# A change to a kernel

A Trainium2 kernel in Tile. Each change is traced through the code before it is run; then its result is given, and at the end why.

## The inputs

From the reference program:

~~~python
D_MODEL = 2048
BATCH = 1
SEQ = 256
DEPTH = 2
ATTN_WIDTH = D_MODEL // 2
DIFF_HEAD_DIM = 64
DIFF_HEADS = ATTN_WIDTH // (2 * DIFF_HEAD_DIM)
S5_WIDTH = D_MODEL // 2
S5_GROUP = 16
S5_GROUPS = S5_WIDTH // S5_GROUP
S5_STATE = 64
IN_WIDTH = 3 * ATTN_WIDTH + S5_WIDTH
MIX_WIDTH = ATTN_WIDTH + S5_WIDTH
Q_BLOCK = 128
RWKV_HEAD = 64
RWKV_HEADS = D_MODEL // RWKV_HEAD
DECAY_LORA = 96
AAA_LORA = 96
GATE_LORA = 256
D_FF = -(-8 * D_MODEL // (3 * 256)) * 256
N_EVEN = (DEPTH + 1) // 2
N_ODD = DEPTH // 2
RMS_EPS = 1e-6
GN_EPS = 64e-5
F32 = jnp.float32
kernel_name = "hybrid_diffattn_s5_rwkv7_sandwich"
~~~

The reference program's inputs, by name, type and shape:

~~~text
x: float32 [1, 256, 2048]
norm_gains: float32 [2, 4, 2048]
ev_w_in: float32 [1, 2048, 4096]
ev_lambda_qk: float32 [1, 4, 64]
ev_attn_subln: float32 [1, 128]
ev_s5_lambda_re: float32 [1, 64, 64]
ev_s5_lambda_im: float32 [1, 64, 64]
ev_s5_log_dt: float32 [1, 64]
ev_s5_b_re: float32 [1, 64, 64, 16]
ev_s5_b_im: float32 [1, 64, 64, 16]
ev_s5_c_re: float32 [1, 64, 16, 64]
ev_s5_c_im: float32 [1, 64, 16, 64]
ev_s5_d: float32 [1, 64, 16]
ev_s5_w_glu: float32 [1, 1024, 1024]
ev_w_out: float32 [1, 2048, 2048]
od_mu: float32 [1, 6, 2048]
od_w_r: float32 [1, 2048, 2048]
od_w_k: float32 [1, 2048, 2048]
od_w_v: float32 [1, 2048, 2048]
od_w0: float32 [1, 2048]
od_w1: float32 [1, 2048, 96]
od_w2: float32 [1, 96, 2048]
od_a0: float32 [1, 2048]
od_a1: float32 [1, 2048, 96]
od_a2: float32 [1, 96, 2048]
od_g1: float32 [1, 2048, 256]
od_g2: float32 [1, 256, 2048]
od_k_k: float32 [1, 2048]
od_k_a: float32 [1, 2048]
od_r_k: float32 [1, 32, 64]
od_ln_w: float32 [1, 2048]
od_ln_b: float32 [1, 2048]
od_w_o: float32 [1, 2048, 2048]
ffn_w_gate: float32 [2, 2048, 5632]
ffn_w_up: float32 [2, 2048, 5632]
ffn_w_down: float32 [2, 5632, 2048]
~~~

## The kernel

This version passes the check below. Parts that the changes do not touch are left out, as marked.

~~~python
import math
from contextlib import ExitStack, contextmanager
import numpy as np
import concourse.bass as bass
import concourse.tile as tile
from concourse import mybir
F32 = mybir.dt.float32
F32R = mybir.dt.float32r
BF16 = mybir.dt.bfloat16
I32 = mybir.dt.int32
AF = mybir.ActivationFunctionType
ALU = mybir.AluOpType
PSUM = bass.MemoryType.PSUM
DRAM = bass.MemoryType.DRAM
P = 128
T = 256
DM = 2048
KD = DM // P
DFF = 5632
KF = DFF // P
CB = 8
NBLK = 6208
GP = 4
NG = 16 // GP
C = 64
NC_ = T // C
LC = 32
HP = 1000
# ... lines 29 to 43 left out
XP = 20000
# ... lines 45 to 47 left out
NW = DM // 512
NF = DFF // 512
LO, LW, LD = 10, 14, 12
TR = 6
PINNED = (mybir.EngineType.Activation, mybir.EngineType.DVE, mybir.EngineType.Pool)
# ... lines 53 to 117 left out
    at, off = {}, 0
    for n, a in parts:
        at[n] = (off, a.shape[1])
# ... lines 121 to 161 left out
def _pack_weights(order, i):
    w = {n: np.asarray(f(i), np.float32) for n, f in WEIGHTS.items()}
    out = np.zeros((NBLK // CB, P, CB, P), np.float32)
    for b, (n, k, m) in enumerate(order):
        s = w[n][k * P:(k + 1) * P, m * P:(m + 1) * P]
        out[b // CB, :s.shape[0], b % CB, :s.shape[1]] = s
    return out.reshape(NBLK // CB, P, CB * P)
class Prog:
    def __init__(self, ctx, tc, d, layouts, dbg=None, stop=99):
        self.tc, self.nc, self.d, self.lay = tc, tc.nc, d, layouts
        self.dbg_fn, self.stop = dbg, stop
        self.n = 0
        self.strict, self.xw = False, []
# ... lines 175 to 181 stand in the diff
        self.sp = E(tc.tile_pool(name="sp", bufs=2))
        self.psg = E(tc.tile_pool(name="psg", bufs=3, space=PSUM))
        self.psa = E(tc.tile_pool(name="psa", bufs=2, space=PSUM))
        self.psb = E(tc.tile_pool(name="psb", bufs=3, space=PSUM))
        self.dp = E(tc.tile_pool(name="dp", bufs=1, space=DRAM))
        self.order = []
        self.wcur = None
        with self.tc.high_priority(offset=50000):
# ... lines 190 to 212 left out
    def slot(self, tag, bufs, dt=F32, shape=None, pool=None):
        return (pool or self.pp).tile(shape or [P, 8, T], dt, tag=tag, name=self.nm(tag), bufs=bufs)
    def arr(self, tag, bufs, n, dt=F32, pool=None):
# ... lines 216 to 228 left out
    def tmp(self, tag, shape=None, dt=F32):
        shape = shape or [P, T]
        n = math.prod(shape[1:])
        tag = self.alias.get(tag, tag)
        bufs, kb = self.TMP[tag]
        assert n <= kb * 256, (tag, shape)
        return (self.sp if tag in ("n", "ts") else self.pp).tile(shape, dt, tag=tag, name=self.nm(tag), bufs=bufs)
    def pg(self):
        return self.psg.tile([P, 512], F32, tag="pg", name=self.nm("pg"))
    def pa(self):
        return self.psa.tile([P, 512], F32, tag="pa", name=self.nm("pa"))
    def pb(self):
        return self.psb.tile([P, 512], F32, tag="pb", name=self.nm("pb"))
    def mm(self, out, lhsT, rhs, start=True, stop=True):
        self.pe(self.nc.tensor.matmul(out, lhsT, rhs, start=start, stop=stop))
    def warm(self, n):
        if n:
            w, ps = self.ident.bitcast(BF16), self.pa()
            for _ in range(n):
                self.pe(self.nc.tensor.matmul(ps[:, :T], w[:, :P], w, start=True, stop=True))
    def pe(self, ins):
# ... lines 250 to 277 stand in the diff
                return [self.slot(*t, F32R, [P, CB * P]) for _ in range(2)]
# ... lines 279 to 285 stand in the diff
            nc.sync.dma_start(r, self.d["wst"][c])
            if raw:
                return (r,)
            if home is not None:
                h, l = self.home(home)
# ... lines 291 to 298 stand in the diff
        self.order.append((w, k, m))
        nc = self.nc
        if b % CB == 0:
            c = b // CB
            self.wcur = self.ahead.pop(c, None) or self.chunk_load(c, raw, pool=pool, home=home)
        assert len(self.wcur) == (1 if raw else 2)
        s = slice((b % CB) * P, (b % CB) * P + P)
        return tuple(t[:, s] for t in self.wcur)
    def blocks(self, w, k, m, n=4, pool=False, home=None):
        o = len(self.order) % CB * P
        assert o + n * P <= CB * P
        for i in range(n):
            self.block(w, k, m + i, pool=pool, home=home)
        return tuple(t[:, o:o + n * P] for t in self.wcur)
    def mmb(self, ps, w, k, m, zh, zl, start, stop):
        o = ps[:, :T]
        if zl is None:
# ... lines 316 to 321 left out
    def n_outer(self, w, m, zH, zL=None, ks=None, ps=None, mid=None):
        self.lab(w + str(m // 4))
        ps = self.pg() if ps is None else ps
        ks = list(ks if ks is not None else range(len(zH)))
# ... lines 326 to 330 left out
    def tile(self, w, m, zH, zL, ks=None):
        self.lab(w + str(m // 4))
        ps = self.pg()
        ks = list(ks if ks is not None else range(len(zH)))
# ... lines 335 to 339 left out
    def k_steps(self, wm, zH, zL=None, tags="gggaabbb"):
        pss = [getattr(self, "p" + tags[a])() for a in range(len(wm))]
# ... lines 342 to 347 left out
    def k_outer(self, wm, zH, zL=None):
        for pss in self.k_steps(wm, zH, zL):
            pass
        return pss
    def hi(self):
        return self.tc.high_priority(offset=HP)
    def split(self, h, l, src, scale=None, lag=False):
        nc = self.nc
        if scale is None:
            nc.scalar.copy(h, src)
        else:
            nc.scalar.activation(h, src, AF.Copy, scale=scale)
        def rest():
            if scale is None:
                nc.vector.tensor_tensor(l, src, h.bitcast(F32), op=ALU.subtract)
            else:
                nc.vector.scalar_tensor_tensor(l, src, scale, h.bitcast(F32), op0=ALU.mult, op1=ALU.subtract)
        if lag:
            return rest
        rest()
    def rms_bc(self, acc, eps=1e-6, half=False, col=None, warm=(0, 0, 0)):
        nc = self.nc
        ps = self.pb()
# ... lines 371 to 384 left out
        for f in sorted({1.0, half}, reverse=True) if half else []:
            R = self.tmp("n")
# ... lines 387 to 397 left out
    def rms(self, ss, eps=1e-6):
        v = self.nc.vector
        s, ms, r = (self.tmp("ts", [P, 1]) for _ in range(3))
        v.tensor_reduce(s, ss, axis=mybir.AxisListType.X, op=ALU.add)
# ... lines 402 to 404 left out
    def rms_two(self, ss, msx, eps=1e-6):
        v, gp = self.nc.vector, self.nc.gpsimd
        s = self.tmp("ts", [P, 3])
        ms, r0, a, b, r1 = (self.tmp("ts", [P, 1]) for _ in range(5))
        v.tensor_reduce(s, ss, axis=mybir.AxisListType.X, op=ALU.add)
# ... lines 410 to 417 left out
    def gain(self, l, j, k):
        o = (l * 4 + j) * 16 + k
        return self.gains[:, o:o + 1]
# ... lines 421 to 423 left out
        def add(self, src, last=False):
            p, nc = self.p, self.p.nc
            sq = p.tmp("n")
            nc.scalar.activation(sq, src, AF.Square)
            if self.cur and not last:
                nc.gpsimd.tensor_tensor(self.cur[0], self.cur[0], sq, op=ALU.add)
            else:
                self.cur.append(sq)
    def halves(self, slots):
        return [t.rearrange("p a b -> p (a b)") for t in slots]
    def load_x(self, src):
        x = self.halves([self.xslots() for _ in range(2)])
        for t in range(2):
            self.nc.sync.dma_start(x[t], src[t])
        return x
    def gain_row(self, l, j, c, n=512, tag="gr"):
        t = self.tmp(tag, [P, n])
        o = (3 * l + j - 1) * DM + c
        self.nc.sync.dma_start(t, self.d["cr"][:, o:o + n])
        return t
# ... lines 444 to 448 left out
    def wide(self, w, n, zH, zL, ks, pss, nb=4, hook=None, first=True, last=True):
        ks = list(ks)
        o = [ps[:, :nb * P] for ps in pss]
        for a, k in enumerate(ks):
            self.lab(w)
            W = self.blocks(w, k, n, nb)
# ... lines 455 to 459 left out
    def skew(self, w, zH, zL, steps, late, homes=(), post=None):
        held, homes = [], list(homes)
        def piece(t, a, W):
            k, n, o, f, e = steps[a]
            self.lab(w)
            self.wmm(o[t], zH[k], zL[k], W, t, f, e)
            if e and post:
                post(t, n // 4, o[t])
        for a, (k, n, *_) in enumerate(steps):
            keep = a >= len(steps) - late
            home = homes.pop(0) if keep and homes and len(self.order) % CB == 0 else None
            self.lab(w)
            W = self.blocks(w, k, n, home=home)
            piece(0, a, W)
            yield 2
            if keep:
                held.append((a, W))
            else:
                piece(1, a, W)
                yield 2
# ... lines 480 to 493 stand in the diff
    def run(self, steps):
        for _ in steps:
            pass
    class Out:
        def __init__(self, p, m, l, j, n=NW, xs=None):
            self.p, self.m, self.l, self.j, self.xs, self.g = p, m, l, j, xs, {}
            self.ss = [p.sp.tile([P, 3, n], F32, tag=f"ss{t}", name=p.nm("ss"), bufs=1) for t in range(2)]
# ... lines 501 to 507 stand in the diff
                self.g[i] = p.gain_row(self.l, self.j, i * 512)
            g = self.g[i]
            ss, m = self.ss[t][:, :, i:i + 1], self.m[t][:, cs]
            junk = lambda: p.tmp("j", [P, 512])
            xt = None
            if self.xs is not None:
                xt = p.tmp("xt", [P, 512])
                nc.sync.dma_start(xt, self.xs[t][:, cs])
            with p.hi():
                if part is not None:
# ... lines 518 to 527 stand in the diff
    def flip(self, ps, src):
        for i in range(src.shape[1] // P):
            self.pe(self.nc.tensor.transpose(ps[:, i * P:(i + 1) * P], src[:, i * P:(i + 1) * P], self.ident))
    def half(self, tiles, k, n, t):
        return tiles[k // 8][:, k % 8:k % 8 + n, t * P:(t + 1) * P]
    def dram(self, shape):
        n = self.nm("dr")
        return self.dp.tile(shape, F32, tag=n, name=n)
    def evac_scaled(self, out, ps, R):
        with self.hi():
            self.nc.vector.tensor_tensor(out, ps, R, op=ALU.mult)
# ... lines 539 to 572 left out
    def sincos(self, x, n):
# ... lines 574 to 580 left out
        rest = 2 * math.pi - c1
# ... lines 582 to 591 left out
        ps, pc = self.sm(n), self.sm(n)
# ... lines 593 to 598 left out
        v.scalar_tensor_tensor(s, ps, 1.0, q, op0=ALU.add, op1=ALU.mult)
# ... lines 600 to 606 left out
        for _ in range(2):
            s2, c2_, ss = self.sm(n), self.sm(n), self.sm(n)
# ... lines 609 to 633 left out
        return self.tc.high_priority(offset=MID)
    def even(self):
        nc, v, gp = self.nc, self.nc.vector, self.nc.gpsimd
        with self.phase("ev"):
# ... lines 638 to 646 left out
            zH, zL = self.arr("Z", 4, 16, F32R), self.arr("Z", 4, 16, F32R)
# ... lines 648 to 653 left out
            _, R, R8 = self.rms_bc(acc.cur, half=0.125, col=r2)
# ... lines 655 to 668 left out
            def s5():
                S = [S0, self.s5_tables(cf, 1)]
# ... lines 671 to 681 left out
            def att():
                for h in range(8):
                    yield from until(lambda: len(st["qk"]) > h and st["vn"] > h // 4)
                    yield LA0
                    yield from self.attn(ce, lam, h, *st["qk"][h], st["v"][:, :, h % 4 * P:h % 4 * P + P], mH[h], mL[h], st)
                    st["att"] += 1
            def main():
                qk = {}
                for w, h in SEQ:
                    if w == "u":
                        ps = yield from self.tile("in", 24 + h, zH, zL)
                        self.evac_scaled(u[h], ps, R)
                        st["u"] += 1
                    elif w == "q":
                        q, k = self.tmp("q"), self.tmp("q")
                        ps = yield from self.tile("in", h, zH, zL)
                        self.evac_scaled(q, ps, R8)
                        ps = yield from self.tile("in", 8 + h, zH, zL)
                        self.evac_scaled(k, ps, R)
                        st["qk"].append((q, k))
                    else:
                        yield from self.values((zH, zL), 4 + h, None, "in", r2, lambda: until(lambda: st["pv"] >= 4 * h), st)
# ... lines 704 to 715 stand in the diff
                yield from first(12, 2)
                for m in range(8):
                    ps = yield from self.tile("glu", m, yH, yL)
                    with self.hi():
                        t, yg, o = self.tmp("t"), self.tmp("t"), self.tmp("t")
                        gp.tensor_tensor(yg, yH[m].bitcast(F32), yL[m].bitcast(F32), op=ALU.add)
                        nc.scalar.activation(t, ps, AF.Tanh, scale=0.5)
                        v.scalar_tensor_tensor(o, t, 1.0, yg, op0=ALU.add, op1=ALU.mult)
                        self.split(gH[m], gL[m], o, 0.5)
                yield from first(14, 2)
# ... lines 726 to 738 stand in the diff
            n = 0
            for d in main():
                n += d
                for side in sides:
                    while side[0] <= n:
                        side[0] = n + next(side[1], 1e9)
# ... lines 745 to 747 left out
    def s5_setup(self, ce):
# ... lines 749 to 751 left out
        keep = self.slot("k", 1, shape=[P, 7, n])
        lr, phi, mag, sn, cs, fr, fi = (keep[:, i] for i in range(7))
# ... lines 754 to 763 left out
        v.tensor_tensor(nre, mag, cs, op=ALU.mult)
# ... lines 765 to 778 left out
    def s5_tables(self, cf, qt):
        self.lab(f"s5t{qt}")
        nc, v, gp = self.nc, self.nc.vector, self.nc.gpsimd
        mag, sn, cs, fr, fi = cf
        NP = 8
        hs = slice(qt * NP, qt * NP + NP)
        S = self.slot("S", 2)
        flat = S.rearrange("p a b -> p (a b)")
        E = flat[:, 0:512].rearrange("p (j i s) -> p j i s", j=NP, i=2)
        M = flat[:, 512:1024].rearrange("p (j i s) -> p j i s", j=NP, i=2)
# ... lines 789 to 818 left out
        gp.tensor_tensor(g, gE, bc(mag, 2), op=ALU.mult)
        w = [self.tmp("s", [P, NP, LC]) for i in range(4)]
        gp.tensor_tensor(w[0], Ec, bc(fr, LC), op=ALU.mult)
        gp.tensor_tensor(w[1], Es, bc(fi, LC), op=ALU.mult)
        gp.tensor_tensor(w[2], Ec, bc(fi, LC), op=ALU.mult)
        gp.tensor_tensor(w[3], Es, bc(fr, LC), op=ALU.mult)
# ... lines 825 to 833 left out
    def s5_in(self, S, qt, u):
        self.lab(f"s5i{qt}")
        nc, v, gp = self.nc, self.nc.vector, self.nc.gpsimd
        NP, M = 8, S["M"]
        zsl = self.xslots if qt % 2 else self.mslots
        S["z"] = z = [zsl(shape=[P, 4, 2, NP, LC]) for _ in range(2)]
        for jj in range(NP):
# ... lines 841 to 851 left out
            for a in range(2):
                cs = slice(4 * a, 4 * a + 4)
# ... lines 854 to 856 left out
    def s5_scan(self, S, qt):
# ... lines 858 to 860 left out
        for c in range(8):
            zc = z[c // 4][:, c % 4]
            if c:
                last = z[(c - 1) // 4][:, (c - 1) % 4, :, :, LC - 1]
# ... lines 865 to 924 left out
    def attn(self, ce, lam, h, q, k, vt, oH, oL, st):
# ... lines 926 to 932 left out
        pss = [self.pa(), self.pa()]
# ... lines 934 to 938 left out
        for qt in range(2):
            nk = P * (qt + 1)
            sc = self.tmp("t2", [P, 2, T])
            mx, nm, ss, rs, r1 = (self.tmp("ts", [P, 2]) for _ in range(5))
# ... lines 943 to 963 left out
        po = self.pb()
        self.mm(po[:, :P], pts[:, :P], vt[:, 0])
        self.mm(po[:, P:T], pts[:, P:T], vt[:, 0], True, False)
        self.mm(po[:, P:T], pts[:, T:], vt[:, 1], False, True)
        st["pv"] += 1
        on = self.tmp("t")
        ms, mse, r2 = (self.tmp("ts", [P, 2]) for _ in range(3))
        for s in range(2):
            nc.scalar.activation(on[:, s * P:s * P + P], po[:, s * P:s * P + P], AF.Square, accum_out=ms[:, s:s + 1])
        v.tensor_scalar(mse, ms, 1.0 / 128, 1e-5, op0=ALU.mult, op1=ALU.add)
        nc.gpsimd.tensor_tensor(r2, mse, self.mhalf, op=ALU.pow)
        for s in range(2):
            nc.scalar.activation(on[:, s * P:s * P + P], po[:, s * P:s * P + P], AF.Copy, scale=r2[:, s:s + 1])
        yield LA3
        self.lab(f"att{h}")
        pt2 = self.pb()
        for s in range(2):
            self.pe(nc.tensor.transpose(pt2[:, s * P:s * P + P], on[:, s * P:s * P + P], self.ident))
        self.split(oH, oL, pt2[:, :T], sub8)
    def ffn(self, x, l, macc):
        nc, v, gp = self.nc, self.nc.vector, self.nc.gpsimd
# ... lines 985 to 994 stand in the diff
            sx = [self.sp.tile([P, NW], F32, tag=f"sx{t}", name=self.nm("sx"), bufs=1) for t in range(2)]
# ... lines 996 to 1012 stand in the diff
                    self.lab(gw)
# ... lines 1014 to 1031 stand in the diff
            some(0, 1)
            r0 = turn(1, 0, 4)
            add(1, 4, 4)
            r0()
            some(1, 0)
# ... lines 1037 to 1051 stand in the diff
            r0()
            r0 = turn(1, 12, 4)
            self.fetch(6, base)
            r0()
            self.fetch(7, base)
            for t in range(2):
                for q in range(NW):
                    nc.scalar.activation(self.tmp("j", [P, 512]), x[t][:, q * 512:(q + 1) * 512], AF.Square,
                                         accum_out=sx[t][:, q:q + 1])
            self.unpin()
            self.run(self.wide(gw, 0, zH, zL, range(12, KD), g, first=False))
            self.run(self.wide(uw, 0, zH, zL, range(KD), u))
            R, Rh, msx = [], [], []
            with self.hi():
                for t in range(2):
# ... lines 1067 to 1069 left out
                    R.append(r), Rh.append(h), msx.append(ms)
            xs = [self.dram([P, DM]) for _ in range(2)]
            for t in range(2):
                nc.sync.dma_start(xs[t][:], x[t])
            pH, pL, todo = [], [], []
# ... lines 1075 to 1086 left out
            def flips():
                while todo:
                    s, t, a = todo.pop(0)
                    self.lab("flips")
                    with self.hi():
                        ps = self.pa()
                        self.flip(ps, a)
                        ts = slice(t * P, t * P + P)
                        self.split(s[:, 0:4, ts], s[:, 4:8, ts], ps.rearrange("p (a b) -> p a b", b=P))
            pair(0, g, u)
            for i in range(1, NF):
                g, u = [self.pg(), self.pb()], [self.pg(), self.pb()]
                self.run(self.wide(gw, 4 * i, zH, zL, range(KD), g, hook=flips))
                self.run(self.wide(uw, 4 * i, zH, zL, range(KD), u, hook=flips))
# ... lines 1101 to 1103 left out
            out = Prog.Out(self, self.halves([self.mslots() for _ in range(2)]), l, 3, xs=None if l else xs)
            for n in range(NW - 1):
                o = [self.pg(), self.pb()]
# ... lines 1107 to 1113 stand in the diff
                if l:
                    self.R0.append(out.R(t))
                else:
# ... lines 1117 to 1124 stand in the diff
        w = self.tmp("n")[:, :2 * 6 * KD].rearrange("p (a i k) -> p a i k", a=2, k=KD)
        mu, mu1 = w[:, 0], w[:, 1]
        self.nc.sync.dma_start(mu, self.d["cm"].rearrange("p (i k) -> p i k", k=KD))
# ... lines 1128 to 1132 left out
    def rwkv(self, x, macc):
        nc, v, gp = self.nc, self.nc.vector, self.nc.gpsimd
        m, R0, R1 = macc.m, self.R0, self.R1
        self.rest = macc.rest
        with self.phase("od") as po:
            self.po = po
            with self.phase("odb"):
                xs = [self.dram([P, DM]) for _ in range(2)]
                co = {}
                vv = self.rwkv_keys(co, po, xs, x, m, R0, R1)
            with self.phase("odc"):
                self.alias = {"gr": "ft", "j": "T"}
                macc = self.rwkv_values(co, po, vv)
# ... lines 1146 to 1160 left out
        co.update(w0h=w0h, a0h=a0h, hka=hka, oka=oka, pc=pc)
# ... lines 1162 to 1174 left out
    def rwkv_keys(self, co, po, xs, x, m, R0, R1):
        nc, v, gp = self.nc, self.nc.vector, self.nc.gpsimd
# ... lines 1177 to 1179 left out
        def mix1(j, k, t, pool=False):
            i = slice(j * KD + k, j * KD + k + 1)
            nc.scalar.activation(t[:, 1:], h[k][:, :T - 1], AF.Copy, scale=mu[:, i])
            gp.memset(t[:, 0:1], 0.0)
            if pool:
                u = self.tmp("m")
                nc.scalar.activation(u, h[k], AF.Copy, scale=mu1[:, i])
# ... lines 1187 to 1189 left out
        def mix(j, HL, k):
            t = self.tmp("m")
            mix1(j, k, t)
            self.split(HL[0][k], HL[1][k], t)
        def mixes(j, tag="MA"):
            HL = self.arr(tag, 4, 16, F32R, po), self.arr(tag, 4, 16, F32R, po)
            for k in range(KD):
                mix(j, HL, k)
            return HL
        mx = lambda: self.arr("MA", 4, 16, F32, po)
        rs = [[self.slot("MB", 4, F32R, pool=po) for _ in range(2)] for _ in range(2)]
        rr = tuple([s[k // 8][:, k % 8] for k in range(KD)] for s in rs)
        def norm(t, q, eng=None):
            cs = slice(q * 512, q * 512 + 512)
            xq, mq = x[t][:, cs], m[t][:, cs]
            with self.hi():
                v.scalar_tensor_tensor(xq, mq, R0[t], xq, op0=ALU.mult, op1=ALU.add)
                if eng:
                    eng.tensor_scalar(mq, xq, R1[t], None, op0=ALU.mult)
                else:
                    nc.scalar.activation(mq, xq, AF.Copy, scale=R1[t])
# ... lines 1211 to 1217 stand in the diff
                w = self.slot("XI", 2, shape=[P, 2, 4, P], pool=po)
                t1, t2 = w[:, 0], w[:, 1]
                if t == 0:
                    gp.memset(t1[:, :, 0:1], 0.0)
                for i in range(4):
                    o, c = (t1[:, i], h[k + i][:, b - 1:b + P - 1]) if t else (t1[:, i, 1:], h[k + i][:, 0:P - 1])
                    nc.scalar.activation(o, c, AF.Copy, scale=mu[:, k + i:k + i + 1])
            return t, k, t1, t2
        def mix4(t, k, t1, t2):
            with self.hi():
# ... lines 1228 to 1230 left out
                return self.split(self.half(rs[0], k, 4, t), self.half(rs[1], k, 4, t), t2, lag=True)
        pss, W, base = [self.pg(), self.pg()], [], len(self.order) // CB
        def some(t, q):
            for k in range(4 * q, min(4 * q + 4, LW)):
                self.lab("wr")
                if t == 0:
# ... lines 1237 to 1248 stand in the diff
        l0()
        l0 = mix4(*w)
# ... lines 1251 to 1268 stand in the diff
        some(0, 3)
        w = turn(1, 1)
        l0()
        norm(1, 2)
        l0 = mix4(*w)
        some(1, 0)
        w = turn(1, 2)
        l0()
        norm(1, 3)
        l0 = mix4(*w)
        some(1, 1)
        w = turn(1, 3)
        l0()
        l0 = mix4(*w)
        self.fetch(7, base)
# ... lines 1284 to 1361 left out
        nc, v, gp = self.nc, self.nc.vector, self.nc.gpsimd
# ... lines 1363 to 1368 left out
        ps = self.pb()
# ... lines 1370 to 1381 left out
        nc.scalar.activation(iv, ld, AF.Exp, scale=-1.0)
# ... lines 1383 to 1386 left out
        nc.scalar.activation(kf, ta, AF.Identity, scale=col("hka"), bias=col("oka"))
# ... lines 1388 to 1393 left out
        ps = self.pb()
# ... lines 1395 to 1407 left out
        ps = self.n_outer("wk", j, *kk)
# ... lines 1409 to 1413 left out
        nc.scalar.activation(sq, k, AF.Square, scale=col("k_k"))
# ... lines 1415 to 1421 left out
        ps = self.pa()
# ... lines 1423 to 1438 left out
        ps = self.pa().rearrange("p (c h t) -> p c h t", c=NC_, h=2)
# ... lines 1440 to 1452 left out
        ps = self.pb()
# ... lines 1454 to 1476 left out
    def inverse2(self, co, po, hf, Td):
# ... lines 1478 to 1481 left out
        A, W = (self.slot("XI", 2, shape=[P, 2, 16, B], pool=po) for _ in range(2))
# ... lines 1483 to 1489 left out
        ps = self.pb()
# ... lines 1491 to 1497 left out
        ps = self.pb()
# ... lines 1499 to 1506 left out
    def values(self, vv, g, V, w="wv", col=None, wait=None, st=None):
        zH, zL = vv
        pss = [self.pg(), self.pg()]
        for k in range(KD):
            h, l = self.blocks(w, k, GP * g)
            for t in range(2):
                self.lab(f"{w}{g}")
                ts = slice(t * P, t * P + P)
                self.mm(pss[t], zH[k][:, ts], h, k == 0, False)
                self.mm(pss[t], zH[k][:, ts], l, False, False)
                self.mm(pss[t], zL[k][:, ts], h, False, k == KD - 1)
                yield 2
        if wait:
            yield from wait()
            st["v"] = V = self.slot("V", 1, shape=[P, 2, 512])
            st["vn"] += 1
        with self.hi():
            if col is not None:
                for t in range(2):
                    self.nc.scalar.activation(V[:, t], pss[t], AF.Copy, scale=col[:, t:t + 1])
            else:
                self.nc.scalar.copy(V[:, 0], pss[0])
                self.nc.vector.tensor_copy(V[:, 1], pss[1])
    def rwkv_values(self, co, po, vv):
        nc, v, gp = self.nc, self.nc.vector, self.nc.gpsimd
# ... lines 1532 to 1538 left out
        part = self.halves([self.xslots(), self.mslots()])
        V = [Vs[:, g % 2] for g in range(NG)]
# ... lines 1541 to 1560 left out
        late = []
        def end():
# ... lines 1563 to 1566 left out
        for s in range(NG * NC_):
# ... lines 1568 to 1576 left out
            while c == NC_ - 1 and g + 1 < NG and g + 1 not in have:
                fill(1)
            nxt = self.chunk(co, g, c, cur, nxt, fill, i2)
            if late and late[0][0] <= s - LAG:
                end()
            if c % 2:
                with self.mid():
                    late.append((s, self.finish(co, g, c // 2, Y, V[g], cur) + (oT[g],)))
            cur = nxt
        fill(FE)
        while late:
            end()
        fill(1000)
        out = Prog.Out(self, [self.halves([self.mslots()])[0], part[1]], 1, 1)
        self.run(self.wo(oT, NG - 1, part, out))
        self.strict = False
        return out
# ... lines 1594 to 1600 stand in the diff
                out.add(pss, n, part)
                continue
            with self.hi():
                for t in range(2):
                    if g == 0:
                        self.nc.scalar.copy(part[t][:, cs], pss[t])
                    else:
# ... lines 1608 to 1619 stand in the diff
        hf, NH, x0 = g // 2, 2 * GP, (g % 2) * 2 * GP
        hr = [slice(0, 64), slice(64, 128)]
        ix = lambda a: a.rearrange("p (x c) t -> p x c t", c=NC_)
        Tt = self.tmp("T", [C, NH, C])
        nc.sync.dma_start(Tt, ix(co["Tf"][hf])[:, x0:x0 + NH, c])
        CH = self.tmp("CH", [P, 2, GP, 2, C])
        nc.sync.dma_start(CH, co["CH"][g][:, c])
# ... lines 1627 to 1631 left out
        for h in range(2):
            nc.sync.dma_start(QB[hr[h], :, h], co["CH"][g][hr[h], c, 0, :, 1])
            nc.sync.dma_start(MV[hr[h], :, 0], ak[:, :, h])
            nc.scalar.copy(VB[hr[h], :, h], vs[:, :, h])
        ps = self.pa()
        for p in range(GP):
            self.mm(ps[:, p * P:(p + 1) * P], CH[:, 1, p].rearrange("p b t -> p (b t)"), QB[:, p].rearrange("p h t -> p (h t)"))
        MU = self.tmp("MU", [C, GP, 2, C])
        pv = ps.rearrange("p (j h t) -> p j h t", h=2, t=C)
# ... lines 1641 to 1662 left out
    def chunk(self, co, g, c, I, nxt, fill, i2):
# ... lines 1664 to 1666 left out
        S, CH, MU, uv, tk = co["S"], I["CH"], I["MU"], I["uv"], I["tk"]
        hd = lambda a: a.rearrange("p (x i) -> p x i", i=C)
        xs = [slice(x * C, x * C + C) for x in range(NH)]
        with self.mid():
# ... lines 1671 to 1678 left out
            gs = self.tmp("gs", [P, 512])
# ... lines 1680 to 1719 left out
        nc, v, gp = self.nc, self.nc.vector, self.nc.gpsimd
# ... lines 1721 to 1741 left out
    def finish2(self, co, g, t, Y, G, o):
        self.lab(f"fin{g}")
        nc, v = self.nc, self.nc.vector
        ps = self.pa()
# ... lines 1746 to 1748 left out
        ts = slice(t * P, t * P + P)
        zz = z.rearrange("p (j t) -> p j t", t=P)
        v.tensor_tensor(zz, ps.rearrange("p (j t) -> p j t", t=P), G, op=ALU.mult)
        self.split(o[:, 0:GP, ts], o[:, GP:2 * GP, ts], zz)
    def forward(self, out):
        macc = self.even()
        x = self.load_x([self.d["cx"][:, t * DM:(t + 1) * DM] for t in range(2)])
        x, macc = self.ffn(x, 0, macc)
        x, macc = self.rwkv(x, macc)
# ... lines 1758 to 1775 stand in the diff
    from concourse.bass_utils import run_bass_kernel_spmd
    inputs = {k: np.asarray(v) for k, v in inputs.items()}
    lays = {k: _layout(f, inputs) for k, f in CONST_SETS.items()}
# ... lines 1779 to 1784 left out
    d = {k: nc.dram_tensor(k, a.shape, F32, kind="ExternalInput").ap() for k, a in arrays.items()}
    d["wst"] = nc.dram_tensor("wst", (NBLK // CB, P, CB * P), F32, kind="ExternalInput").ap()
    out = nc.dram_tensor("out", (P, KD, T), F32, kind="ExternalOutput").ap()
    with tile.TileContext(nc, schedule_with_timeline_sim=True) as tc, ExitStack() as ctx:
        p = Prog(ctx, tc, d, {k: (l, a.shape[1]) for k, (a, l) in lays.items()})
        p.forward(out)
    assert len(p.order) == NBLK
    arrays["wst"] = _pack_weights(p.order, inputs)
# ... lines 1793 to 1795 left out
~~~

## The check

Each version is built for the chip and then run in the instruction-level simulator with its race detector on. The run must end, and the outputs must be finite and agree with the reference within bounds. A version can fail by a data race, a semaphore race, a deadlock, NaN or inf, wrong values, a read of memory that it has not written, or a refusal by the build. The simulator fills memory that was never written with NaN and refuses most reads of bytes that still belong to an earlier tile. Tile gives a tile its slot at its first write; tiles of one tag take their slots in the order in which the code first writes them, while other ready work may be reordered; a deadlock over slots is found when the kernel is built. The race detector takes semaphore waits and drains, with what follows from them, as order. Queue order serves between TensorE's matmuls and transposes, except in the row-tile case below; on another engine it does not order a compute instruction's write after an earlier compute instruction's read, whatever the distance. It also counts as data races, when nothing orders them, two engines on one PSUM bank and 32-partition quadrant, reads included; two matmuls from different row tiles of one tiling mode into one bank and quadrant; and two Pool instructions in which different Q7 cores both read or both write the same 16 partitions, the cores being counted from each operand's start partition. A wait on an engine's compute instruction covers its earlier compute instructions. Most reads of SBUF or PSUM bytes last written under another tensor's name are refused, padding included.

## Change 1, to the kernel above

~~~diff
--- before.py
+++ after.py
@@ -175,7 +175,7 @@
         self.ahead = {}
         self.alias = {}
         self.R0, self.R1 = [], []
-        self.mark, self.loose, self.gate = None, set(), {}
+        self.mark, self.gate = None, {}
         E = ctx.enter_context
         self.cp = E(tc.tile_pool(name="cp", bufs=1))
         self.wp = E(tc.tile_pool(name="wp", bufs=3))
@@ -250,28 +250,32 @@
         if self.strict:
             self.tc.keep_in_program_order(ins)
     def pin(self):
-        self.mark, self.loose, self.gate = self.nc.cur_bb.bb.instructions[-1], set(), {}
+        self.mark, self.late, self.spots, self.gate = self.nc.cur_bb.bb.instructions[-1], [], {}, {}
+    def due(self, n=0):
+        while len(self.late) > n:
+            self.spots.setdefault(self.nc.cur_bb.bb.instructions[-1].name, []).extend(self.late.pop(0))
     def unpin(self):
         traced = self.nc.cur_bb.bb.instructions
         start = next(k for k in reversed(range(len(traced))) if traced[k] is self.mark) + 1
+        moved = {i.name for a in self.spots.values() for i in a}
         last = {}
-        for i in traced[start:]:
-            if i.engine in PINNED and i.name not in self.loose:
-                if i.engine in last:
-                    self.after(i, last[i.engine])
-                last[i.engine] = i
+        for a in traced[start:]:
+            for i in ([] if a.name in moved else [a]) + self.spots.get(a.name, []):
+                if i.engine in PINNED:
+                    if i.engine in last:
+                        self.after(i, last[i.engine])
+                    last[i.engine] = i
+        assert not self.late
         self.mark, self.gate = None, last
     def after(self, i, j):
         self.tc.add_manual_dep(i, j.name, mybir.DependencyInfo(mybir.DependencyClass.NoSync, mybir.DependencyReason.DATA),
                                reason="order")
-    def gated(self, ins, loose=False):
+    def gated(self, ins):
         i = ins.ins
-        if loose:
-            self.loose.add(i.name)
-        elif self.mark is None and i.engine in self.gate:
+        if self.mark is None and i.engine in self.gate:
             self.after(i, self.gate[i.engine])
-    def fetch(self, i, base, home=None, loose=False):
-        self.ahead[base + i] = self.chunk_load(base + i, home=home, hp=XP if loose else HP, loose=loose)
+    def fetch(self, i, base, home=None):
+        self.ahead[base + i] = self.chunk_load(base + i, home=home)
     def home(self, t):
         if isinstance(t, tuple):
             if t[0] == "CH":
@@ -279,7 +283,7 @@
             t = self.slot(*t, F32R, pool=t[0] == "MA" and self.po or None)
         t = t.rearrange("p a b -> p (a b)")
         return [t[:, :CB * P], t[:, CB * P:]]
-    def chunk_load(self, c, raw=False, hp=None, pool=False, home=None, loose=False):
+    def chunk_load(self, c, raw=False, hp=None, pool=False, home=None):
         nc = self.nc
         with self.tc.high_priority(offset=HP if hp is None else hp):
             r = self.wp.tile([P, CB * P], F32, tag="wr", name=f"wr{c}")
@@ -291,8 +295,8 @@
             else:
                 h = self.wp.tile([P, CB * P], F32R, tag="wh", name=f"wh{c}")
                 l = self.wp.tile([P, CB * P], F32R, tag="wl", name=f"wl{c}")
-            self.gated(nc.scalar.copy(h, r), loose)
-            self.gated((nc.gpsimd if pool else nc.vector).tensor_tensor(l, r, h.bitcast(F32), op=ALU.subtract), loose)
+            self.gated(nc.scalar.copy(h, r))
+            self.gated((nc.gpsimd if pool else nc.vector).tensor_tensor(l, r, h.bitcast(F32), op=ALU.subtract))
             return (h, l)
     def block(self, w, k, m, raw=False, pool=False, home=None):
         b = len(self.order)
@@ -480,14 +484,15 @@
         for a, W in held:
             piece(1, a, W)
             yield 2
-    def seam(self, out, R, part=None):
+    def seam(self, out, R, part=None, x=None):
         def post(t, i, ps):
             if i == NW - 1 and t == 0:
                 self.pin()
-            n = len(self.nc.cur_bb.bb.instructions)
-            out.half(t, i, ps, part, i == NW - 1)
+            end = self.nc.cur_bb.bb.instructions[-1]
+            out.seam(t, i, ps, part and part(t, i), x)
             if t:
-                self.loose.update(a.name for a in self.nc.cur_bb.bb.instructions[n:])
+                traced = self.nc.cur_bb.bb.instructions
+                self.late.append(traced[next(k for k in reversed(range(len(traced))) if traced[k] is end) + 1:])
             elif i == NW - 1:
                 R(0)
         return post
@@ -501,7 +506,7 @@
         def add(self, pss, i, part=None):
             for t in range(2):
                 self.half(t, i, pss[t], part)
-        def half(self, t, i, ps, part=None, last=False):
+        def half(self, t, i, ps, part=None):
             p, nc, cs = self.p, self.p.nc, slice(i * 512, i * 512 + 512)
             v, gp = nc.vector, nc.gpsimd
             if i not in self.g:
@@ -518,10 +523,32 @@
                     v.tensor_tensor(m, ps, part[t][:, cs], op=ALU.add)
                     ps = m
                 nc.scalar.activation(junk(), ps, AF.Square, accum_out=ss[:, 0])
-                (gp if part is not None and not last else v).tensor_tensor(m, ps, g, op=ALU.mult)
+                (gp if part is not None else v).tensor_tensor(m, ps, g, op=ALU.mult)
                 if xt is not None:
                     v.scalar_tensor_tensor(xt, xt, 2.0, m, op0=ALU.mult, op1=ALU.mult, accum_out=ss[:, 1])
                     nc.scalar.activation(junk(), m, AF.Square, accum_out=ss[:, 2])
+        def ready(self, i):
+            with self.p.tc.high_priority(offset=HP):
+                self.g[i] = [self.p.gain_row(self.l, self.j, i * 512 + o, 256, "n") for o in (0, 256)]
+        def seam(self, t, i, ps, part=None, x=None):
+            p, nc, v, c = self.p, self.p.nc, self.p.nc.vector, i * 512
+            ss, m = self.ss[t][:, :, i:i + 1], self.m[t]
+            junk = lambda: p.pb()
+            with p.hi():
+                if part is not None:
+                    for o, a in part:
+                        v.tensor_tensor(m[:, c + o:c + o + a.shape[1]], ps[:, o:o + a.shape[1]], a, op=ALU.add)
+                    ps = m[:, c:c + 512]
+                if part is not None:
+                    nc.scalar.activation(junk(), ps, AF.Square, accum_out=ss[:, 0])
+                for o in (0, 256):
+                    v.tensor_tensor(m[:, c + o:c + o + 256], ps[:, o:o + 256], self.g[i][o // 256], op=ALU.mult)
+                if part is None:
+                    nc.scalar.activation(junk(), ps, AF.Square, accum_out=ss[:, 0])
+                if x is not None:
+                    v.scalar_tensor_tensor(junk(), x[t][:, c:c + 512], 2.0, m[:, c:c + 512], op0=ALU.mult, op1=ALU.mult,
+                                           accum_out=ss[:, 1])
+                    nc.scalar.activation(junk(), m[:, c:c + 512], AF.Square, accum_out=ss[:, 2])
         def R(self, t, msx=None):
             with self.p.hi():
                 return self.p.rms(self.ss[t][:, 0])[0] if msx is None else self.p.rms_two(self.ss[t], msx[t])
@@ -704,12 +731,17 @@
                 gH, gL = self.arr("Z", 4, 8, F32R), self.arr("Z", 4, 8, F32R)
                 part = self.halves([self.slot("Z", 4) for _ in range(2)])
                 yield from until(lambda: st["att"] >= OH)
+                tail = []
                 def first(n, nb=4):
                     pss = [self.pg(), self.pg()]
                     yield from self.wide("out", n, mH, mL, range(0, OH), pss, nb)
                     with self.hi():
                         for t in range(2):
-                            nc.scalar.copy(part[t][:, n * P:(n + nb) * P], pss[t][:, :nb * P])
+                            to = part[t][:, n * P:(n + nb) * P]
+                            if t and n >= 12:
+                                to = self.tmp("n")
+                                tail.append(to)
+                            nc.scalar.copy(to, pss[t][:, :nb * P])
                 for n in range(0, 12, 4):
                     yield from first(n)
                 yield from until(lambda: st["s5"] == 4)
@@ -726,13 +758,15 @@
                 yield from until(lambda: st["att"] == 8)
                 out = Prog.Out(self, self.halves([self.mslots() for _ in range(2)]), 0, 1)
                 ks = range(OH, 16)
+                out.ready(NW - 1)
                 for n in range(NW - 1):
                     pss = [self.pg(), self.pg()]
                     yield from self.wide("out", 4 * n, mH + gH, mL + gL, ks, pss)
                     out.add(pss, n, part)
+                rest = lambda t, i: [(0, tail[0]), (256, tail[1])] if t else [(0, part[0][:, 512 * i:512 * i + 512])]
                 pss = [self.pg(), self.pg()]
                 yield from self.skew("out", mH + gH, mL + gL, [(k, 4 * NW - 4, pss, k == OH, k == 15) for k in ks], LO,
-                                     [("S", 2), ("S", 2)], self.seam(out, lambda t: self.R0.append(out.R(t)), part))
+                                     [("S", 2), ("S", 2)], self.seam(out, lambda t: self.R0.append(out.R(t)), rest))
                 st["out"] = out
             sides = [[0, att()], [L0, s5()]]
             self.strict = STRICT
@@ -985,10 +1019,8 @@
         out, m, R0 = macc, macc.m, self.R0
         gw, uw, dw = f"gate{l}", f"up{l}", f"down{l}"
         with self.phase(f"ffn{l}"):
-            pa, gs = self.slot("PA", 4, F32R), []
-            for q in range(4):
-                with self.tc.high_priority(offset=XP):
-                    gs.append(self.gain_row(l, 2, q * 512, tag="e"))
+            pa = self.slot("PA", 4, F32R)
+            zs = [self.tmp("e", [P, 512])]
             sH, sL = ([self.slot("Z", 4, F32R) for _ in range(2)] for _ in range(2))
             zH, zL = ([s[k // 8][:, k % 8] for k in range(KD)] for s in (sH, sL))
             pb = self.slot("PB", 3, F32R)
@@ -996,17 +1028,18 @@
             self.strict = True
             def add(t, k, n):
                 cs = slice(k * P, (k + n) * P)
-                xp, xg = x[t][:, cs], m[t][:, cs]
                 with self.hi():
-                    v.scalar_tensor_tensor(xp, xg, R0[t], xp, op0=ALU.mult, op1=ALU.add)
-                    v.tensor_tensor(xg, xp, gs[k // 4][:, k % 4 * P:(k % 4 + n) * P], op=ALU.mult)
+                    v.scalar_tensor_tensor(x[t][:, cs], m[t][:, cs], R0[t], x[t][:, cs], op0=ALU.mult, op1=ALU.add)
             def turn(t, k, n):
                 self.lab("stage")
                 with self.hi():
-                    ps = self.pa()
-                    self.flip(ps, m[t][:, k * P:(k + n) * P])
-                    pv = ps[:, :n * P].rearrange("p (a b) -> p a b", b=P)
-                    return self.split(self.half(sH, k, n, t), self.half(sL, k, n, t), pv, lag=True)
+                    ps, z = self.pa(), zs.pop(0) if zs else self.tmp("e", [P, 512])
+                    self.flip(ps, x[t][:, k * P:(k + n) * P])
+                    for i in range(n):
+                        nc.scalar.activation(z[:, i * P:(i + 1) * P], ps[:, i * P:(i + 1) * P], AF.Copy,
+                                             scale=self.gain(l, 2, k + i))
+                    zv = z[:, :n * P].rearrange("p (a b) -> p a b", b=P)
+                    return self.split(self.half(sH, k, n, t), self.half(sL, k, n, t), zv, lag=True)
             g, u, W, base = [self.pg(), self.pb()], [self.pg(), self.pb()], [], len(self.order) // CB
             def some(t, q):
                 for k in range(4 * q, 4 * q + 4):
@@ -1014,18 +1047,21 @@
                     if t == 0:
                         W.append(self.blocks(gw, k, 0))
                     self.wmm(g[t], zH[k], zL[k], W[k], t, k == 0, False)
-            for i in range(2):
-                self.fetch(i, base, ("PC", 2), loose=True)
+            self.fetch(0, base, ("PC", 2))
             add(0, 0, 1)
             add(0, 1, 3)
             r0, r1 = turn(0, 0, 1), turn(0, 1, 3)
+            self.due(2)
             r0()
+            self.fetch(1, base, ("PC", 2))
             add(0, 4, 4)
             r1()
-            self.fetch(2, base)
+            self.due(1)
             some(0, 0)
             r0 = turn(0, 4, 4)
+            self.fetch(2, base)
             r0()
+            self.due()
             R0.append(out.R(1))
             self.fetch(3, base)
             add(1, 0, 4)
@@ -1037,15 +1073,15 @@
             r0 = turn(1, 4, 4)
             add(0, 8, 4)
             r0()
-            self.fetch(4, base)
+            self.fetch(4, base, pa)
             some(1, 1)
             r0 = turn(0, 8, 4)
             add(1, 8, 4)
             r0()
             r0 = turn(1, 8, 4)
+            self.fetch(5, base, pb)
             add(0, 12, 4)
             r0()
-            self.fetch(5, base)
             self.run(self.wide(gw, 0, zH, zL, range(8, 12), g, first=False, last=False))
             r0 = turn(0, 12, 4)
             add(1, 12, 4)
@@ -1107,7 +1143,9 @@
                 self.run(self.wide(dw, 4 * n, pH, pL, range(KF), o, hook=flips))
                 out.add(o, n)
             o = [self.pg(), self.pb()]
-            ks = [*range(20), *range(36, KF), *range(32, 36), *range(20, 32)]
+            ks = [*range(36, KF), *range(20), *range(32, 36), *range(20, 32)]
+            out.ready(NW - 1)
+            x = self.load_x([a[:] for a in xs])
             steps = [(k, 4 * NW - 4, o, k == ks[0], k == ks[-1]) for k in ks]
             self.R0, self.R1 = [], []
             def rest(t):
@@ -1117,8 +1155,7 @@
                     for a, b in zip((self.R0, self.R1), out.R(t, msx)):
                         a.append(b)
             out.rest = rest
-            self.run(self.skew(dw, pH, pL, steps, LD, [("Z", 4)] * (3 if l else 4), self.seam(out, rest)))
-            x = self.load_x([a[:] for a in xs])
+            self.run(self.skew(dw, pH, pL, steps, LD, [("Z", 4)] * (3 if l else 4), self.seam(out, rest, x=None if l else x)))
             return x, out
     def mix_consts(self):
         v = self.nc.vector
@@ -1211,7 +1248,7 @@
         def turn(t, q):
             self.lab("mix")
             with self.hi():
-                ps = self.pb()
+                ps = self.pa()
                 self.flip(ps, m[t][:, q * 512:q * 512 + 512])
                 k, b = 4 * q, t * P
                 nc.scalar.copy(self.half(hs, k, 4, t), ps.rearrange("p (a b) -> p a b", b=P))
@@ -1237,12 +1274,11 @@
                     W.append(self.blocks("wr", k, 0))
                 self.wmm(pss[t], rr[0][k], rr[1][k], W[k], t, k == 0, False)
         self.strict = True
-        for i in range(4):
-            self.fetch(i, base, ("MA", 4), loose=True)
-        self.fetch(4, base, loose=True)
+        self.fetch(0, base, ("MA", 4))
         norm(0, 0, v)
         w = turn(0, 0)
         norm(0, 1)
+        self.fetch(1, base, ("MA", 4))
         l0 = mix4(*w)
         w = turn(0, 1)
         norm(0, 2)
@@ -1251,18 +1287,22 @@
         some(0, 0)
         w = turn(0, 2)
         l0()
+        self.fetch(2, base, ("MA", 4))
         l0 = mix4(*w)
+        self.due()
         norm(0, 3)
         some(0, 1)
         w = turn(0, 3)
         l0()
+        self.fetch(3, base, ("MA", 4))
         self.rest(1)
         l0 = mix4(*w)
-        self.fetch(5, base)
+        self.fetch(4, base)
         norm(1, 0, v)
         some(0, 2)
         w = turn(1, 0)
         l0()
+        self.fetch(5, base)
         norm(1, 1)
         l0 = mix4(*w)
         self.fetch(6, base)
@@ -1594,7 +1634,7 @@
     def wo(self, oT, g, part, out=None):
         zH, zL = ({g * GP + p: oT[g][:, a + p] for p in range(GP)} for a in (0, GP))
         ks = range(g * GP, g * GP + GP)
-        for n in range(NW - 3 if out else NW):
+        for n in range(NW - 2 if out else NW):
             pss, cs = [self.pg(), self.pg()], slice(n * 512, n * 512 + 512)
             yield from self.wide("wo", 4 * n, zH, zL, ks, pss)
             if out:
@@ -1608,12 +1648,14 @@
                         self.nc.vector.tensor_tensor(part[t][:, cs], pss[t], part[t][:, cs], op=ALU.add)
         if out:
             steps = []
-            for n in range(NW - 3, NW):
+            for n in range(NW - 2, NW):
+                out.ready(n)
                 pss = [self.pg(), self.pb()]
                 steps += [(k, 4 * n, pss, k == ks[0], k == ks[-1]) for k in ks]
             self.R0 = []
-            yield from self.skew("wo", zH, zL, steps, len(steps), [("CH", 2), ("MA", 4), ("MA", 4)],
-                                 self.seam(out, lambda t: self.R0.append(out.R(t)), part))
+            yield from self.skew("wo", zH, zL, steps, len(steps), [("CH", 2)],
+                                 self.seam(out, lambda t: self.R0.append(out.R(t)),
+                                           lambda t, i: [(0, part[t][:, 512 * i:512 * i + 512])]))
     def chunk_in(self, co, g, c, Vs):
         self.lab(f"pre{g}")
         nc, v = self.nc, self.nc.vector
@@ -1758,18 +1800,23 @@
         x, macc = self.ffn(x, 1, macc)
         m, R = macc.m, self.R0
         nc, v = self.nc, self.nc.vector
-        def last(t, q):
+        def add(t, q):
             cs = slice(q * 512, q * 512 + 512)
             v.scalar_tensor_tensor(x[t][:, cs], m[t][:, cs], R[t], x[t][:, cs], op0=ALU.mult, op1=ALU.add)
-            ps = self.pa()
+        def turn(t, q):
+            cs, ps = slice(q * 512, q * 512 + 512), self.pa()
             self.flip(ps, x[t][:, cs])
             (nc.scalar.copy if q % 2 else v.tensor_copy)(m[t][:, cs], ps)
             nc.sync.dma_start(out[:, 4 * q:4 * q + 4, t * P:(t + 1) * P], m[t][:, cs].rearrange("p (a b) -> p a b", b=P))
-        for q in range(NW):
-            last(0, q)
-        macc.rest(1)
-        for q in range(NW):
-            last(1, q)
+        for t in range(2):
+            add(t, 0)
+            for q in range(NW):
+                if q < NW - 1:
+                    add(t, q + 1)
+                turn(t, q)
+            if t == 0:
+                self.due()
+                macc.rest(1)
         self.unpin()
 def kernel(**inputs):
     import concourse.bacc as bacc
~~~

### Trace

1. The diff, hunk by hunk.
 - `__init__`, `pin`, `due`, `unpin`: `loose` is replaced by `late` (lists of traced instructions) and `spots` (the name after which they are re-inserted). `unpin` chains ACT, DVE and Pool in that edited order.
 - `gated`, `fetch`, `chunk_load`: the `loose` flag is gone, and every fetch uses HP.
 - `seam` in Prog: it calls `out.seam` and appends the t=1 instructions to `late`.
 - `Out.half`, `Out.ready`, `Out.seam`: gains go to two `n` tiles of 256 columns; junk outputs go to `pb` PSUM tiles (`psb`, 3 bufs).
 - `even`: columns 1536 to 2047 of t=1's partial go to two `n` tiles in `tail`.
 - `ffn` start: the gain moves from a DVE multiply to an ACT scale at the PSUM read; `e` tiles stage z; `due(2)`, `due(1)` and `due()` are inserted; fetches 1, 2, 4 and 5 move, and 4 and 5 get homes.
 - `ffn` end: `ks` is reordered, `ready` is called, and `load_x` moves before the last skew.
 - `rwkv_keys`: `turn` uses `pa`; fetches are spread out; one `due()` is added.
 - `wo`: two skewed column groups instead of three, with homes `[("CH", 2)]`.
 - `forward`: `last` is split into `add` and `turn`; `due()` precedes `macc.rest(1)`.

2. Attributes. Is `self.late` set before any use? `__init__` no longer sets `loose` and never sets `late`. `pin` sets it in `post` at `i == NW - 1 and t == 0`, and appends occur only at t=1. The skew runs t=0's last piece before t=1's, because the last steps are held, so `pin` precedes every append. Every printed `due` follows a seam. This closes.

3. Counts of `late`. After `even` there is one post for t=1, so len is 1: `due(2)` and `due(1)` pop nothing and `due()` pops it. After ffn 0 len is 1, popped in `rwkv_keys`. After `wo` there are posts (1,2) and (1,3), so len is 2: `due(2)` pops nothing, `due(1)` pops the group of (1,2), and `due()` pops the group of (1,3). After ffn 1 len is 1, popped in `forward`. The assertion `not self.late` holds.

4. Data order of moved groups. `out.R(1)` reads `ss[1]`, written by the late group. In `ffn`, `R0.append(out.R(1))` follows `due()`. In `rwkv_keys`, `self.rest(1)` follows it. In `forward`, `macc.rest(1)` follows it. On those data the edited chain agrees with the true dependences.

5. Values of the gain move. Formerly z was (m·R0 + x) times the gain row, then transposed. Now x is transposed, and block i is scaled by `self.gain(l, 2, k + i)`, a `[P, 1]` column for features (k+i)·128 onward. That is the same product if the gains column set carries index j=2, as its signature suggests; its contents are left out. The split then takes `zv`, which lies in SBUF and is f32. This closes on the printed lines.

6. Columns of `tail`. `first(12, 2)` and `first(14, 2)` give 256 columns each, and `rest` returns offsets 0 and 256 for t=1. `out.seam` adds `ps[:, o:o + 256]`. Correct. Groups 0 to 2 still read `part[1]` below column 1536. Correct.

7. New operands. ACT and DVE write fp32 junk into PSUM, and the Trainium skill's PSUM page permits a 4-byte write by either engine. `scalar_tensor_tensor(junk(), x, 2.0, m)` has both inputs in SBUF and so no second PSUM input. Legal. Each live junk tile has a bank of its own under Tile, so it does not share `ps`'s bank.

8. Slots of `n`, `e` and `x`. The TMP table, `xslots` and the lines that place `pH` are left out, so the bufs for the two tails plus two gain tiles, and for the early `load_x`, cannot be counted. The verdict does not rest on them.

9. Order of first writes of tag `pb`. A late instruction now first-writes a `pb` tile from a position moved down the ACT chain. Which `pb` tiles are traced between its code position and its spot?
 - After `even`: `pss` are both `pg`. The next printed `pb` writes are `g[1]` in `some(1, 0)`, after `due()`. No conflict.
 - After ffn 0: `o[1]` is first written in the early steps of the skew, before any post. `rwkv_keys` uses `pg` for `pss`, and `turn` now uses `pa`. `due()` comes before any printed `pb` use. No conflict.
 - After ffn 1: `forward` uses `pa` only. No conflict.

10. The same question for `wo`, with g = 3 and `ks` = 12 to 15. `steps` holds four k for n=2 and four for n=3, each with `pss = [self.pg(), self.pb()]`, and `late` is `len(steps)` = 8, so every step is held. Traced order:
 - t=0, n=2 into pg; post(0,2) writes junk J02 (`pb`).
 - t=0, n=3 into pg; post(0,3) pins and writes junk J03 (`pb`).
 - t=1, n=2 matmuls into A (`pb`); post(1,2) writes junk J12 (`pb`), a late group.
 - t=1, n=3 matmuls into B (`pb`); post(1,3) writes junk J13 (`pb`), a late group.
 The first writes of tag `pb` are therefore J02, J03, A, J12, B, J13. Three slots are enough in number, but Tile takes first writes of a tag in code order, so B's first matmul cannot be placed before J12.

11. Where does J12 go? It is `nc.scalar.activation(junk(), ps, AF.Square, ...)` with `part` given. Its group is popped at `due(1)` in ffn 1, after `add(0, 4, 4)` and `r1()`. In `unpin`, ACT's chain is then: post(0,3), ..., the scaled copies of `turn(0, 0, 1)` and `turn(0, 1, 3)`, the copy of fetch 1, then J12. `self.after` makes J12 wait for them by a manual edge.

12. What do those copies need? `ps[:, i * P:(i + 1) * P]`, which `self.flip` writes by TensorE transposes. `flip` passes through `self.pe`, which under `self.strict` calls `keep_in_program_order`. `ffn` sets `self.strict = True` before its first `add`, so the flips are ordered. Are B's matmuls ordered as well? `mm` also goes through `pe`. The line `self.strict = False` stands directly after `self.run(self.wo(oT, NG - 1, part, out))`, and `rwkv_keys` sets it True earlier; whether a left-out line clears it in between is not shown, though that reset has a purpose only if it is True there. With it True, B's matmuls precede the flips on TensorE.

13. Cycle: B's first matmul waits for J12's first write (tag order); J12 waits for the copies of `turn` (chain); the copies wait for the flips (data); the flips wait for B's matmuls (TensorE program order). Can any edge be dropped? The flips need `x[0]` with `R0[0]` from post(0,3), so they are not themselves late. J12 is not a loose instruction any more: the old code left t=1's instructions out of the chain and put junk in SBUF, which avoided both edges.

14. Weighing. Counts, operands, gain values and columns close; the unseen slot counts stay open. The first fault met is the slot-order cycle at the seam from `wo` to ffn 1, at column groups 2 and 3. It does not depend on timing. Forecast: the scheduler finds no legal next instruction while building, a deadlock over `pb` slots.

Verdict before the run: it deadlocks (chance of passing: 22 in 100).

### Result

The version deadlocked.

~~~text
DeadlockException: Deadlock detected!
Tile H1261_12455 (needed by I-12475, InstMemset from kernel.py::1423) is waiting for a slot of tag 'H' of pool 'odb' (bufs=4); all of that tag's slots are held by H1052_10373, H1053_10374, H1195_11921, H1228_12188.
Tile n2046_22131 (needed by I-22132, InstDMACopy from kernel.py::446) is waiting for a slot of tag 'n' of pool 'sp' (bufs=5); all of that tag's slots are held by n1836_17126, n1837_17128, n1840_17132, n1841_17134, n994_8662.
Tile M1154_11231 (needed by I-11232, InstMemset from kernel.py::1209) is waiting for a slot of tag 'M' of pool 'sp' (bufs=2); all of that tag's slots are held by M1141_11212, M996_8667.
Tile wr376_10723 (needed by I-10724, InstDMACopy from kernel.py::290) is waiting for a slot of tag 'wr' of pool 'wp' (bufs=3); all of that tag's slots are held by wr373_10562, wr374_10575, wr375_10666.
Tile wh373_10564 (needed by I-10566, InstTensorCopy from kernel.py::298) is waiting for a slot of tag 'wh' of pool 'wp' (bufs=3); all of that tag's slots are held by wh371_10477, wh372_10526, wh373_10540.
Tile MA1113_10932 (needed by I-10964, InstMemset from kernel.py::1220) is waiting for a slot of tag 'MA' of pool 'od' (bufs=4); all of that tag's slots are held by MA1060_10383, MA1063_10404, MA1068_10459, MA1112_10931.
If the tiles on a line above must be live at the same time, raise bufs= for their tag or give some of them another tag.
  line 1835, in kernel: with tile.TileContext(nc, schedule_with_timeline_sim=True) as tc, ExitStack() as ctx:
~~~

## Trying a fix

The message names `wh373` twice, waiting and holding, beside `wh371` and `wh372`: chunks 371 and 373 were loaded outside their fetches. The earlier counts make `base` 368. `some(0, 1)` uses chunks 2 and 3, `some(0, 2)` uses 4 and 5, yet the change puts `fetch(3)` and `fetch(5)` after them. `block` therefore loads both itself, chunk 371 into `wh` instead of `MA`. `W` holds 371, 372 and 373 for t=1; the late `fetch(5)` loads chunk 373 again and needs a fourth slot, and its pinned ACT copy stands before `turn(1, 1)`, whose data `some(1, 1)`, the last user of chunk 371, needs. Each fetch must precede its use; moving them keeps homes and pinning. Step 13's `pb` cycle is separate and would likely appear next: B waits for J12. Taking both `wo` accumulators from `pg` removes that edge and keeps the deferral.

~~~diff
--- before.py
+++ after.py
@@ -1292,16 +1292,16 @@
         self.due()
         norm(0, 3)
+        self.fetch(3, base, ("MA", 4))
         some(0, 1)
         w = turn(0, 3)
         l0()
-        self.fetch(3, base, ("MA", 4))
         self.rest(1)
         l0 = mix4(*w)
         self.fetch(4, base)
         norm(1, 0, v)
+        self.fetch(5, base)
         some(0, 2)
         w = turn(1, 0)
         l0()
-        self.fetch(5, base)
         norm(1, 1)
         l0 = mix4(*w)
@@ -1651,5 +1651,5 @@
             for n in range(NW - 2, NW):
                 out.ready(n)
-                pss = [self.pg(), self.pb()]
+                pss = [self.pg(), self.pg()]
                 steps += [(k, 4 * n, pss, k == ks[0], k == ks[-1]) for k in ks]
             self.R0 = []
~~~

Chunks 0 to 3 take the four `MA` homes, and chunks 4, 5 and 6 the three `wh` slots, each loaded once before its use. In `wo` the t=0 accumulators free their `pg` slots at once; A and B hold two of three until their spots, leaving one for `g[0]`. The risk lies in left-out lines and in later seams that this deadlock hid, such as slot sharing across phases or a data race. Chance of passing: 66 in 100.

The patched version passed the check.

The run confirms that the two fetch moves together with the `wo` change pass the check; the patched version was not run on a chip. The `wo` hunk is not proven necessary. The fetch moves cure the fault. Given up: A and B now hold two of three `pg` slots until their spots. The fetches printed in `ffn` already precede their uses.

## Why change 1 failed

Slots of a tag go by first write in code order, as the section on the check states, so a tile that no matmul reads can still block the ring. A fetch saves a load only if traced before the block that consumes its chunk: `block` takes it from `ahead` or loads it itself. The earlier kernel kept this order: fetches 0 to 4 stood before the first `norm`, and fetch 5 before `some(0, 2)`.

On a chip. The build stops while the instructions are being ordered, so no program exists and nothing reaches a chip.

The trace in hindsight. The forecast was right. Its cause was wrong: no step counted fetches against `some`, and no `pb` tile is in the message. Step 1 misreads one fetch of `ffn`: `self.fetch(4, base, pa)` stands where `self.fetch(4, base)` stood, so fetch 4 gains a home but does not move. Step 14 is false: "The first fault met is the slot-order cycle at the seam from `wo` to ffn 1". The first is the `wh` cycle in `rwkv_keys`, before `wo`.

The results neither confirm nor refute the cycle of steps 10 to 13. The patched version lacks it: B comes from `pg`, so it no longer queues behind J12. Step 8's unseen `n` count is printed in the message, bufs=5; four holders, n1836 to n1841, are likely `wo`'s gains, so that wait looks downstream.

To carry over. When a change moves prefetches among the uses of a chunked stream, recount which chunk each use consumes and check that every fetch is traced before it. A late fetch here loads the chunk twice and, where the fetch names a home, moves the used copy into another tag's slots.
